# A change to a kernel

A Trainium2 kernel in raw Bass. Each change is traced through the code before it is run; then its result is given, and at the end why.

## The inputs

From the reference program:

~~~python
D_MODEL = 1024
BATCH = 1
SEQ = 1024
DEPTH = 1
CHUNK = 64
D_MIX = D_MODEL
A_WIDTH = 512
A_GROUPS = 4
A_GROUP_DIM = A_WIDTH // A_GROUPS
A_BLOCK = 128
B_HEADS = 8
B_HEAD_DIM = 64
B_WIDTH = B_HEADS * B_HEAD_DIM
B_KV_DIM = B_HEAD_DIM
IDX_HEADS = 8
IDX_DIM = 64
TOPK_MAX = 256
Q_BLOCK = 128
NORM_EPS = 1e-6
NEG = -1e30
IN_SIZES = (A_WIDTH, A_WIDTH, A_WIDTH,
            B_WIDTH, B_KV_DIM, B_KV_DIM, B_WIDTH,
            IDX_HEADS * IDX_DIM, IDX_DIM, IDX_HEADS)
D_IN = 3272
kernel_name = "hybrid_sgu_dsa_chunk_causal_block"
_drawn_inputs = setup_inputs
def setup_inputs(seed: int = 0) -> dict:
    key = jax.random.key(seed)
    ks = jax.random.split(key, 11)
    f32 = jnp.float32
    return {
        "x": jax.random.normal(ks[0], (BATCH, SEQ, D_MODEL), f32),
        "norm_gain": 1.0 + 0.02 * jax.random.normal(ks[1], (DEPTH, D_MODEL), f32),
        "w_in": jax.random.normal(ks[2], (DEPTH, D_MODEL, D_IN), f32) * D_MODEL ** -0.5,
        "sgu_norm_gain": 1.0 + 0.02 * jax.random.normal(ks[3], (DEPTH, A_WIDTH), f32),
        "sgu_w": jax.random.normal(ks[4], (DEPTH, A_GROUPS, A_BLOCK, A_BLOCK), f32) * A_BLOCK ** -0.5,
        "sgu_b": 1.0 + 0.1 * jax.random.normal(ks[5], (DEPTH, A_GROUPS, A_BLOCK), f32),
        "q_norm_gain": 1.0 + 0.02 * jax.random.normal(ks[6], (DEPTH, B_HEAD_DIM), f32),
        "k_norm_gain": 1.0 + 0.02 * jax.random.normal(ks[7], (DEPTH, B_HEAD_DIM), f32),
        "idx_k_norm_gain": 1.0 + 0.02 * jax.random.normal(ks[8], (DEPTH, IDX_DIM), f32),
        "branch_norm_gain": 1.0 + 0.02 * jax.random.normal(ks[9], (DEPTH, D_MIX), f32),
        "w_out": jax.random.normal(ks[10], (DEPTH, D_MIX, D_MODEL), f32) * D_MIX ** -0.5,
    }
def setup_inputs(seed=0):
    import zlib
    import numpy as np
    out = dict(_drawn_inputs(seed))
    spreads = {}
    factors = {'sgu_norm_gain': 8.0,
     'sgu_b': 2.994,
     'q_norm_gain': 8.0,
     'k_norm_gain': 8.0,
     'branch_norm_gain': 5.554}
    for name, (base, spread) in spreads.items():
        noise = np.random.default_rng([zlib.crc32(name.encode()), seed]).standard_normal(out[name].shape)
        drawn = base * np.exp(spread * noise) if base else spread * noise
        out[name] = __import__('jax').numpy.asarray(drawn.astype(out[name].dtype))
    for name, factor in factors.items():
        out[name] = (out[name] * factor).astype(out[name].dtype)
    return out
~~~

## The kernel

This version passes the check below. Parts that the changes do not touch are left out, as marked.

~~~python
from contextlib import ExitStack
import concourse.bass as bass
from concourse import mybir
F32 = mybir.dt.float32
F32R = mybir.dt.float32r
F16 = mybir.dt.float16
BF16 = mybir.dt.bfloat16
I32 = mybir.dt.int32
I8 = mybir.dt.int8
ALU = mybir.AluOpType
ACT = mybir.ActivationFunctionType
AX = mybir.AxisListType
P = 128
HALF = 64
BANK = 512
TOPK = 256
# ... lines 17 to 19 left out
def hybrid_block(nc, x, norm_gain, w_in, sgu_norm_gain, sgu_w, sgu_b, q_norm_gain, k_norm_gain,
                 idx_k_norm_gain, branch_norm_gain, w_out, out):
    _, S, D = x.shape
    T = S // P
    KB = D // P
    G = sgu_w.shape[1]
    H = 8
    DH = q_norm_gain.shape[1]
    A_W = G * P
    B_W = H * DH
# ... lines 30 to 40 left out
    KVI, IQ, BQ, AV, AU, AZ, BZ, O1, O2 = range(9)
# ... lines 42 to 47 left out
    ROUNDS_FROM = 2
    SPLIT = 5
    sc_off = {t: sum(keys(s) for s in range(T0, t)) for t in range(T0, T)}
    SC_COLS = sum(keys(t) for t in range(T0, T))
    ctx = ExitStack()
    with ctx:
        def psum(name, shape):
            return ctx.enter_context(nc.psum_tensor(name, shape, F32))
        def sem(name):
            return ctx.enter_context(nc.semaphore(name))
# ... lines 58 to 60 left out
        def place(name, shape, dt, at=None):
            n = size_of[dt]
            for s in shape[1:]:
                n *= s
            where = top[0] if at is None else at
            if at is None:
                top[0] = where + (n + 31) // 32 * 32
                assert top[0] <= nc.sbuf_usable_end, (name, top[0] - nc.sbuf_usable_end)
            return nc.alloc_sbuf_tensor_at(name, shape, dt, offset=where)
        w_hi = [place(f"w_hi{i}", [P, KB, BANK], F32R) for i in range(2)]
        w_lo = [place(f"w_lo{i}", [P, KB, BANK], F32R) for i in range(2)]
        NSTAGE = 3
        stage = place("stage", [P, NSTAGE, BANK], F32)
        mixT_hi = place("mixT_hi", [P, KB, P], F32R, at=top[0] - 4 * NSTAGE * BANK)
# ... lines 75 to 79 left out
        def place_x(name, shape, dt):
            n = size_of[dt]
            for s in shape[1:]:
                n *= s
            t = place(name, shape, dt, at=cur[0])
            cur[0] += (n + 31) // 32 * 32
            assert cur[0] <= end_x, name
            return t
        q_stack = [place_x(f"q_stack{i}", [P, H, P], F32R) for i in range(2)]
        probs = place_x("probs", [P, 2, S], F32)
        probsT_hi = place_x("probsT_hi", [P, T, 4, P], F32R)
        probsT_lo = place_x("probsT_lo", [P, T, 4, P], F32R)
# ... lines 92 to 98 stand in the diff
        qi_stack = [place(f"qi_stack{i}", [P, H, P], F32R, at=zone_y + 4096 * i) for i in range(2)]
        relu_sb = place("relu_sb", [P, 2, S], F32, at=zone_y + 8192)
        zone_s = top[0]
        score = place("score", [P, SC_COLS], F32)
        kvi_raw = place("kvi_raw", [P, KB, N0], F32, at=zone_s)
# ... lines 104 to 109 stand in the diff
        ki_ll = place("ki_ll", [P, S], F32R)
        v_hl = place("v_hl", [P, T, 2 * DH], F32R)
        negdist = place("negdist", [P, S], F16)
        near = place("near", [P, TOPK], F32)
        ident = place("ident", [P, P], F32)
        fold = place("fold", [P, DH], F32)
        nat = place("nat", [P, 2, BANK], F32)
        ysq = place("ysq", [P, B_W], F32, at=top[0] - 8 * BANK)
        yz = place("yz", [P, B_W], F32, at=top[0] - 4 * BANK)
# ... lines 119 to 163 left out
        ya_tmp = wT_sgu
        CONSTS = 16 * 9
        ps_proj = [psum(f"ps_proj{i}", [P, BANK]) for i in range(2)]
# ... lines 167 to 172 stand in the diff
        kvi_loaded = sem("kvi_loaded")
        stage_loaded = [sem(f"stage_loaded{i}") for i in range(NSTAGE)]
        g_in_loaded = sem("g_in_loaded")
# ... lines 176 to 182 left out
        w_lo_done = sem("w_lo_done")
# ... lines 184 to 224 left out
        q_step = sem("q_step")
        q_normed = sem("q_normed")
        mask_ready = sem("mask_ready")
        q_loaded = [sem(f"q_loaded{i}") for i in range(2)]
        z_loaded = [sem(f"z_loaded{i}") for i in range(2)]
        res_loaded = sem("res_loaded")
        qT_done = sem("qT_done")
        q_hi_done = sem("q_hi_done")
        q_lo_done = sem("q_lo_done")
        s_done = sem("s_done")
        max_done = sem("max_done")
        exp_done = sem("exp_done")
# ... lines 237 to 255 left out
        mixB_done = sem("mixB_done")
        mT_done = sem("mT_done")
        m_hi_done = sem("m_hi_done")
        m_lo_done = sem("m_lo_done")
        out_acc = sem("out_acc")
        out_ready = sem("out_ready")
        out_stored = sem("out_stored")
# ... lines 263 to 285 left out
        tp_slot = {key: n % 2 for n, key in enumerate(tp_plan)}
# ... lines 287 to 313 left out
        def _(sp):
# ... lines 315 to 328 left out
            def rows(t):
                return slice(P * t, P * (t + 1))
# ... lines 331 to 348 left out
            with nc.allow_non_contiguous_dma(reason="gains as columns, a few KiB"):
                sp.dma_start(g_out[:, :], col(branch_norm_gain[0], P)).then_inc(consts_loaded, 16)
                sp.dma_start(bias_s[:, :], sgu_b[0].rearrange("g i -> i g")).then_inc(consts_loaded, 16)
            sp.dma_start(vg_row[:, :], sgu_norm_gain[0].partition_broadcast(P)).then_inc(consts_loaded, 16)
            sp.dma_start(sgu_raw[:, :, :], sgu_w[0].rearrange("g i j -> i g j")).then_inc(sgu_loaded, 16)
# ... lines 354 to 361 left out
            def store_z(t):
                sp.wait_ge(proj_evac, unit(BZ, t) + 1)
                sp.dma_start(z_dram[P * t:P * (t + 1), :],
                             nat[:, unit(BZ, t) % 2, :]).then_inc(z_stored[t % 2], 16)
            def store_q(t):
                sp.wait_ge(q_normed, t + 1)
# ... lines 368 to 376 left out
            for c in (AU, AZ, BZ):
                for k in range(KB):
                    load_w(c, k)
                if c == AZ:
                    for i in range(2):
                        sp.wait_ge(q_stored[i], 16 * T // 2)
                    sp.wait_ge(vgain_done, T)
                    for t in range(2):
                        load_q(t)
            for t in range(T):
                if t == 0:
                    for k in range(NSTAGE):
                        load_w(O1, k)
                elif t + NSTAGE - 1 < KB:
                    load_w(O1, t + NSTAGE - 1)
                store_z(t)
            def load_z(t):
                if t >= 2:
# ... lines 395 to 406 stand in the diff
                sp.wait_ge(z_stored[i], 16 * T // 2)
            sp.wait_ge(proj_done, UNITS)
            for t in range(2):
                load_z(t)
            load_res(0)
            for k in range(NSTAGE, KB):
                load_w(O2, k)
            for t in range(T + 2):
                if t + 2 < T:
# ... lines 416 to 426 stand in the diff
            pool.wait_ge(setup_step, 1)
            pool.affine_select(out=ident[:, :], in_=ident[:, :], compare_op=ALU.not_equal, fill=1.0, base=0,
                               pattern=[[-1, P]], channel_multiplier=1).then_inc(ident_ready, 1)
            pool.wait_ge(ident_ready, 1)
            pool.tensor_tensor(fold[:, :], ident[:, 0:DH], ident[:, DH:P], ALU.add).then_inc(fold_ready, 1)
# ... lines 432 to 442 left out
            def scale_w(n):
                raw, _, _, k = w_block(n)
# ... lines 445 to 455 left out
            def split_w(n):
                raw, hi, lo, _ = w_block(n)
                pool.wait_ge(w_hi_done, n + 1)
                pool.tensor_tensor(lo, raw, hi.bitcast(F32), ALU.subtract).then_inc(w_lo_done, 1)
            def rstd_rows(t):
                pool.wait_ge(ss_done, t + 1)
                pool.tensor_scalar(rstd_x[:, t:t + 1], ss_x[:, t:t + 1], 1.0 / D, EPS, ALU.mult,
                                   ALU.add).then_inc(ms_ready, 1)
# ... lines 464 to 466 left out
            def k_rows(t):
                rows = kvi[:, t % 2, :]
                pool.wait_ge(proj_evac, unit(KVI, t) + 1)
                pool.tensor_copy(v_hl[:, t, 0:DH], rows[:, DH:NKV]).then_inc(kvi_used, 1)
# ... lines 471 to 473 left out
                pool.tensor_tensor(v_hl[:, t, DH:2 * DH], rows[:, DH:NKV], v_hl[:, t, 0:DH].bitcast(F32),
                                   ALU.subtract).then_inc(kvi_used, 1)
                pool.wait_ge(kstat_done, 2 * (t + 1))
                pool.tensor_scalar(krstd[:, t % 2, :], kstat[:, t % 2, 1:3], EPS, 1.0,
                                   ALU.add, ALU.mult).then_inc(kms_ready, 1)
# ... lines 479 to 499 left out
            def av(t):
                pool.wait_ge(vstat_done, t + 1)
                pool.tensor_scalar(vrstd[:, :], vstat[:, :, 1], EPS, 1.0, ALU.add, ALU.mult).then_inc(veps_done, 1)
# ... lines 503 to 509 left out
            def au_r(t):
                pool.wait_ge(ya_ms_done, t + 1)
                pool.tensor_scalar(ya_r[:, t, :], ya_ms[:, t, :], EPS, 1.0, ALU.add, ALU.mult).then_inc(ya_eps_done, 1)
                pool.wait_ge(ya_eps_done, t + 1)
                pool.tensor_tensor(ya_r[:, t, :], ya_r[:, t, :], nhalf[:, 0:G], ALU.pow).then_inc(ya_r_done, 1)
            def bq(t):
                rows = nat[:, unit(BQ, t) % 2, :]
# ... lines 517 to 519 left out
                pool.tensor_scalar(qr[:, :], qss[:, :], 1.0 / DH, EPS, ALU.mult, ALU.add).then_inc(q_step, 1)
# ... lines 521 to 541 left out
                    au_r(t - 1)
            au_r(T - 1)
            for c in (BZ, O1):
# ... lines 545 to 551 stand in the diff
            def finish_b(t):
                pool.wait_ge(y_half, 2 * (t + 1))
                pool.wait_ge(z_loaded[t % 2], 16 * (t // 2 + 1))
                if t >= 1:
                    pool.wait_ge(mixB_done, t)
                pool.tensor_tensor(yz[:, :], yb[:, t % 2, :], z_in[:, t % 2, :], ALU.mult).then_inc(y_gated, 1)
                pool.wait_ge(y_ss, t + 1)
                pool.tensor_scalar(yr[:, :], yss[:, :], 1.0 / DH, EPS, ALU.mult, ALU.add).then_inc(y_step, 1)
                pool.wait_ge(y_step, 2 * t + 1)
                pool.tensor_tensor(yr[:, :], yr[:, :], nhalf[:, :], ALU.pow).then_inc(y_step, 1)
            for k in range(KB):
                split_w(KB * O2 + k)
# ... lines 564 to 568 left out
        def _(act):
            with nc.allow_non_contiguous_dma(reason="a gain as columns, 4 KiB"):
                act.dma_start(g_in[:, :], norm_gain[0].rearrange("(k p) -> p k", p=P)).then_inc(g_in_loaded, 16)
            def hi_w(n):
                c, k = divmod(n, KB)
                act.wait_ge(w_scaled, n + 1)
                if k == 0 and c >= 2:
                    act.wait_ge(proj_done, T if c == 2 else unit(c - 1, 0))
                if c == KVI:
                    act.copy(w_hi[0][:, k, 0:N0], kvi_raw[:, k, :]).then_inc(w_hi_done, 1)
                else:
                    act.copy(w_hi[c % 2][:, k, :], stage[:, (n - KB) % NSTAGE, :]).then_inc(w_hi_done, 1)
# ... lines 581 to 586 left out
            def hi_x(t):
                act.wait_ge(xT_done, t + 1)
                act.copy(xT_hi[:, :, P * t:P * (t + 1)],
                         ps_lg[t % 2][:, :].rearrange("p (k s) -> p k s", k=KB)).then_inc(x_hi_done, 1)
# ... lines 591 to 719 left out
            def hi_q(t):
# ... lines 721 to 723 left out
                for odd in range(2):
                    half = slice(HALF * odd, HALF * (odd + 1))
                    act.activation(q_stack[t % 2][0:HALF, odd:H:2, :],
                                   ps_tp[tp_slot[("q", t)]][half, :].rearrange("p (h s) -> p h s", h=H // 2),
                                   ACT.Copy, scale=gq[half, 0:1]).then_inc(q_hi_done, 1)
            def exps(t, h):
                m = head_no(t, h)
                act.wait_ge(max_done, m + 1)
# ... lines 732 to 736 left out
            def hi_pT(t, h):
                m = head_no(t, h)
                for g in range(1 + (t >= 4)):
                    blocks = slice(4 * g, min(t + 1, 4 * g + 4))
# ... lines 741 to 744 left out
                    act.copy(probsT_hi[:, blocks, m % 4, :],
                             ps_tp[tp_slot[("p", t, h, g)]][:, 0:P * nb].rearrange("p (b s) -> p b s", b=nb)
                             ).then_inc(pT_hi_done, 1)
            def copy_yT(t, half):
                n = 2 * t + half
# ... lines 750 to 753 left out
            def y_square(t):
                act.wait_ge(y_half, 2 * (t + 1))
                if t > 0:
# ... lines 757 to 767 stand in the diff
                             ).then_inc(m_hi_done, 1)
            hi_q(0)
            exps(0, 0)
            for t in range(T):
                for h in range(H):
                    m = head_no(t, h)
                    if m + 1 < T * H:
                        exps(*divmod(m + 1, H))
# ... lines 776 to 778 left out
                        hi_q(t + 1)
                    if h == 0 and t > 0:
                        copy_yT(t - 1, 1)
# ... lines 782 to 789 stand in the diff
            y_square(T - 1)
            hi_mix(T - 1)
        @block.tensor
        def _(pe):
            issued = []
            def tp(key):
                assert tp_plan[len(issued)] == key
                if len(issued) >= 2:
                    pe.wait_ge(*tp_release(issued[-2]))
                issued.append(key)
                return ps_tp[tp_slot[key]]
            def xT(t):
# ... lines 802 to 804 left out
                for k in range(KB):
                    mm = pe.transpose(ps_lg[t % 2][:, P * k:P * (k + 1)], x_in[:, t % 4, P * k:P * (k + 1)],
                                      ident[:, :])
                mm.then_inc(xT_done, 1)
            def project(c, t, between=lambda k: None):
# ... lines 810 to 816 left out
                hi, lo = w_hi[c % 2], w_lo[c % 2]
                for k in range(KB):
                    between(k)
                    if first:
                        pe.wait_ge(w_lo_done, KB * c + k + 1)
                    rows = slice(P * t, P * (t + 1))
                    for i, (a, b) in enumerate(((xT_hi, hi), (xT_lo, hi), (xT_hi, lo))):
                        mm = pe.matmul(ps_proj[u % 2][:, 0:n], a[:, k, rows], b[:, k, 0:n],
                                       start=(k == 0 and i == 0), stop=(k == KB - 1 and i == 2))
                mm.then_inc(proj_done, 1)
            def kT(t):
                bank = tp(("k", t))
                for i in range(2):
                    pe.wait_ge(khat_done, 2 * t + i + 1)
                    mm = pe.transpose(bank[:, P * i:P * (i + 1)],
                                      khat[:, i, :, :].rearrange("p a d -> p (a d)"), ident[:, :])
                mm.then_inc(kT_done, 1)
            def four_pairs(bank, rows):
                for j in range(H // 2):
                    mm = pe.transpose(bank[:, P * j:P * (j + 1)], rows[:, P * j:P * (j + 1)], ident[:, :])
                return mm
            def qiT(t):
                pe.wait_ge(proj_evac, unit(IQ, t) + 1)
                four_pairs(tp(("qi", t)), nat[:, unit(IQ, t) % 2, :]).then_inc(qiT_done, 1)
# ... lines 841 to 904 left out
            def qT(t):
                pe.wait_ge(q_loaded[t % 2], 16 * (t // 2 + 1))
                four_pairs(tp(("q", t)), q_in[t % 2][:, :]).then_inc(qT_done, 1)
            def scores(t, h):
# ... lines 909 to 911 left out
                if m >= 2:
                    pe.wait_ge(max_done, m - 1)
                dot_keys(ps_lg[m % 2], q_stack[t % 2], h, k_hh, k_ll, keys(t)).then_inc(s_done, 1)
            def pT(t, h):
                m = head_no(t, h)
                pe.wait_ge(exp_done, m + 1)
                for g in range(1 + (t >= 4)):
                    bank = tp(("p", t, h, g))
                    for b in range(4 * g, min(t + 1, 4 * g + 4)):
                        mm = pe.transpose(bank[:, P * (b % 4):P * (b % 4 + 1)],
                                          probs[:, m % 2, P * b:P * (b + 1)], ident[:, :])
                    mm.then_inc(pT_done, 1)
            def pv(j):
# ... lines 925 to 932 left out
                for b in range(t + 1):
                    for i, part in enumerate((probsT_hi, probsT_lo)):
                        mm = pe.matmul(ps_pv[:, out_cols].rearrange("p (h s) -> p h s", h=2), v_hl[:, b, :],
                                       part[:, b, pair, :], start=(b == 0 and i == 0), stop=(b == t and i == 1))
                mm.then_inc(pv_done, 1)
            def turn_y(t, half):
                n = 2 * t + half
                pe.wait_ge(yT_copied, n + 1)
                bank = tp(("y", t, half))
                if n == 0:
                    pe.wait_ge(fold_ready, 1)
# ... lines 944 to 970 stand in the diff
            for c in (AZ, BZ):
                for t in range(T):
                    if (c, t) == (BZ, T - 1):
                        qT(0)
# ... lines 975 to 981 stand in the diff
                for h in range(H):
                    m = head_no(t, h)
# ... lines 984 to 990 stand in the diff
                    if m % 2 == 0 and m > 0:
                        pv(m // 2 - 1)
                    if h == YT_AT[0]:
                        turn_y(t, 0)
                    if h == YT_AT[1] and t > 0:
                        turn_y(t - 1, 1)
                    pT(t, h)
# ... lines 998 to 1009 stand in the diff
            def then(ins):
                steps[0] += 1
                ins.then_inc(dve_step, 1)
                dve.wait_ge(dve_step, steps[0])
            def lo_x(t):
                dve.wait_ge(x_hi_done, t + 1)
                rows = slice(P * t, P * (t + 1))
                dve.tensor_tensor(xT_lo[:, :, rows], ps_lg[t % 2][:, :].rearrange("p (k s) -> p k s", k=KB),
                                  xT_hi[:, :, rows].bitcast(F32), ALU.subtract).then_inc(x_lo_done, 1)
            def k_stats(t):
                rows = kvi[:, t % 2, :]
# ... lines 1021 to 1025 left out
                dve.tensor_tensor_reduce(bn_tmp, rows[:, 0:DH], rows[:, 0:DH], 1.0 / DH, 0.0, ALU.mult,
                                         ALU.add, kstat[:, t % 2, 2:3]).then_inc(kstat_done, 1)
            def k_norm(t):
                rows = kvi[:, t % 2, :]
# ... lines 1030 to 1035 left out
                dve.tensor_scalar(khat[:, 1, :, :], twice(rows[:, NKV:NKV + DH]), kstat[:, t % 2, 0:1],
                                  krstd[:, t % 2, 0:1], ALU.subtract, ALU.mult).then_inc(khat_done, 1)
            def lo_k(t):
                dve.wait_ge(k_hi_done, 2 * (t + 1))
                bank = ps_tp[tp_slot[("k", t)]]
                cols = slice(P * t, P * (t + 1))
                dve.scalar_tensor_tensor(out=k_ll[:, cols], in0=bank[:, 0:P], scalar=gk[:, 0:1],
                                         in1=k_hh[:, cols].bitcast(F32), op0=ALU.mult, op1=ALU.subtract)
                dve.scalar_tensor_tensor(out=ki_ll[:, cols], in0=bank[:, P:2 * P], scalar=gik[:, 0:1],
                                         in1=ki_hh[:, cols].bitcast(F32), op0=ALU.mult,
                                         op1=ALU.subtract).then_inc(k_lo_done, 1)
# ... lines 1047 to 1052 left out
            def lo_w(n):
                c, k = divmod(n, KB)
                dve.wait_ge(w_hi_done, n + 1)
                if c == KVI:
                    raw, hi, lo = kvi_raw[:, k, :], w_hi[0][:, k, 0:N0], w_lo[0][:, k, 0:N0]
                else:
                    raw, hi, lo = stage[:, k % NSTAGE, :], w_hi[c][:, k, :], w_lo[c][:, k, :]
                dve.tensor_tensor(lo, raw, hi.bitcast(F32), ALU.subtract).then_inc(w_lo_done, 1)
# ... lines 1061 to 1139 left out
            def step_last(b):
                dve.wait_ge(act_counted, (T - SPLIT) * (32 - b))
                for i, t in enumerate(range(SPLIT, T)):
                    last = too_few(b, sign_sum[:, i:i + 1], delta[:, t:t + 1], keys(t) - 2.0 * TOPK + 1.0,
                                   ALU.is_gt)
                then(last)
                settle(b, slice(SPLIT, T)).then_inc(cand_ready, 1)
                dve.wait_ge(cand_ready, 33 - b)
            def after_ties():
                last = slice(SPLIT, T)
# ... lines 1150 to 1155 left out
                then(dve.tensor_tensor(succ[:, last], succ[:, last], cand[:, last], ALU.bitwise_xor))
                then(dve.tensor_scalar(delta[:, last], cnt[:, last], TOPK - 0.5, -1.0, ALU.is_ge, ALU.mult))
                then(dve.tensor_tensor(succ[:, last], succ[:, last], delta[:, last], ALU.bitwise_and))
                then(dve.tensor_tensor(cand[:, last], cand[:, last], succ[:, last], ALU.bitwise_xor))
            def select(t):
                row = score[:, sc_off[t]:sc_off[t] + keys(t)]
                thr = cand_f[:, t:t + 1]
                n = keys(t)
                if selected[0]:
                    dve.wait_ge(mask_ready, selected[0])
# ... lines 1166 to 1178 stand in the diff
                rows = nat[:, unit(AV, t) % 2, :]
                dve.wait_ge(proj_evac, unit(AV, t) + 1)
                for g in range(G):
                    last = dve.bn_stats(bn6[:, g, :], rows[:, P * g:P * (g + 1)])
                then(last)
                if t > 0:
                    dve.wait_ge(vgain_done, t)
                for g in range(G):
                    last = dve.bn_aggr(vstat[:, g, :], bn6[:, g, :])
                last.then_inc(vstat_done, 1)
            def av_norm(t):
                rows = nat[:, unit(AV, t) % 2, :]
                dve.wait_ge(vstat_done, t + 1)
                for g in range(G):
                    cols = rows[:, P * g:P * (g + 1)]
                    last = dve.scalar_tensor_tensor(out=cols, in0=cols, scalar=vstat[:, g, 0:1],
                                                    in1=vg_row[:, P * g:P * (g + 1)],
                                                    op0=ALU.subtract, op1=ALU.mult)
                last.then_inc(vhat_done, 1)
            def gate(t):
                dve.wait_ge(sgu_done, t + 1)
                dve.tensor_tensor(y_a[:, t, :].rearrange("p (g c) -> p g c", g=G),
                                  ps_tp[tp_slot[("sgu", t)]][:, :].rearrange("p (g c) -> p g c", g=G),
                                  bias_s[:, :].unsqueeze(2).broadcast_to([P, G, P]),
                                  ALU.add).then_inc(gate_ready, 1)
            def ya_square(t):
                dve.wait_ge(ya_done, t + 1)
                for g in range(G):
                    cols = y_a[:, t, P * g:P * (g + 1)]
                    last = dve.tensor_tensor_reduce(ya_tmp[:, g, :], cols, cols, 1.0 / P, 0.0, ALU.mult, ALU.add,
                                                    ya_ms[:, t, g:g + 1])
                last.then_inc(ya_ms_done, 1)
            def mix_a(t):
                dve.wait_ge(proj_evac, unit(AZ, t) + 1)
                dve.wait_ge(ya_r_done, t + 1)
                for g in range(G):
                    cols = slice(P * g, P * (g + 1))
                    last = dve.scalar_tensor_tensor(out=y_a[:, t, cols], in0=y_a[:, t, cols],
                                                    scalar=ya_r[:, t, g:g + 1],
                                                    in1=nat[:, unit(AZ, t) % 2, cols],
                                                    op0=ALU.mult, op1=ALU.mult)
                last.then_inc(mixA_done, 1)
            def q_sums(t):
                dve.wait_ge(q_sq, t + 1)
                if t > 0:
                    dve.wait_ge(q_normed, t)
                dve.tensor_reduce(qss[:, :], q_sq_tmp.rearrange("p (h d) -> p h d", h=H), AX.X,
# ... lines 1226 to 1231 stand in the diff
                if last and work["last"]:
                    step_last(work["last"].pop(0))
# ... lines 1234 to 1240 stand in the diff
                    then(dve.memset(cand[:, :].bitcast(F32), 0.0))
                if t == 1:
                    sum_heads(T - 1)
                    dve.memset(delta[:, T - 1:T], 0).then_inc(cand_ready, 1)
                q_sums(t)
                background(True, t >= ROUNDS_FROM)
            for t in range(T):
# ... lines 1248 to 1251 left out
                background(True, True)
            for t in range(T):
                if t == 0:
                    gate(T - 1)
                ya_square(t)
                background(True, True)
# ... lines 1258 to 1265 stand in the diff
                    half = slice(HALF * odd, HALF * (odd + 1))
                    dve.scalar_tensor_tensor(
                        out=q_stack[t % 2][HALF:P, odd:H:2, :],
                        in0=ps_tp[tp_slot[("q", t)]][half, :].rearrange("p (h s) -> p h s", h=H // 2),
                        scalar=gq[half, 0:1], in1=q_stack[t % 2][0:HALF, odd:H:2, :].bitcast(F32),
                        op0=ALU.mult, op1=ALU.subtract).then_inc(q_lo_done, 1)
            def bias_max(t, h):
                m = head_no(t, h)
                dve.wait_ge(s_done, m + 1)
                if m >= 2:
                    dve.wait_ge(pT_done, group_no(*last_group(m - 2)) + 1)
                if t < T0:
                    d = near[:, TOPK - keys(t):TOPK]
                else:
                    if h == 0:
                        dve.wait_ge(mask_ready, t - T0 + 1)
                    d = score[:, sc_off[t]:sc_off[t] + keys(t)]
                dve.tensor_tensor_reduce(probs[:, m % 2, 0:keys(t)], ps_lg[m % 2][:, 0:keys(t)], d,
                                         -(2.0 ** -(h + 1)), BIG, ALU.add, ALU.min,
                                         negmax[:, t % 2, h:h + 1]).then_inc(max_done, 1)
            def lo_pT(t, h):
                m = head_no(t, h)
                for g in range(1 + (t >= 4)):
                    blocks = slice(4 * g, min(t + 1, 4 * g + 4))
                    nb = blocks.stop - blocks.start
                    dve.wait_ge(pT_hi_done, group_no(t, h, g) + 1)
                    dve.tensor_tensor(probsT_lo[:, blocks, m % 4, :],
                                      ps_tp[tp_slot[("p", t, h, g)]][:, 0:P * nb].rearrange(
                                          "p (b s) -> p b s", b=nb),
                                      probsT_hi[:, blocks, m % 4, :].bitcast(F32),
                                      ALU.subtract).then_inc(pT_lo_done, 1)
            def y_rows(t, half):
                n = 2 * t + half
                heads = slice(4 * half, 4 * half + 4)
                if half == 0 and t > 1:
                    dve.wait_ge(mT_done, 2 * (t - 1))
                rows = yb[:, t % 2, B_W // 2 * half:B_W // 2 * (half + 1)].rearrange("p (h d) -> p h d", h=4)
                dve.wait_ge(exp_done, H * t + 4 * (half + 1))
# ... lines 1304 to 1306 left out
                dve.tensor_tensor(rows, ps_tp[tp_slot[("y", t, half)]][:, 0:B_W // 2].rearrange(
                    "p (h d) -> p h d", h=4), rden[:, heads].unsqueeze(2).broadcast_to([P, 4, DH]),
                                  ALU.mult).then_inc(y_half, 1)
            def mix_b(t):
                dve.wait_ge(y_gated, t + 1)
                dve.wait_ge(y_step, 2 * (t + 1))
                dve.tensor_tensor(yb[:, t % 2, :].rearrange("p (h d) -> p h d", h=H),
                                  yz[:, :].rearrange("p (h d) -> p h d", h=H),
                                  yr[:, :].unsqueeze(2).broadcast_to([P, H, DH]), ALU.mult).then_inc(mixB_done, 1)
            def y_sums(t):
# ... lines 1317 to 1336 stand in the diff
            for t in range(T):
                for h in range(H):
# ... lines 1339 to 1348 stand in the diff
                        y_rows(t, 0)
# ... lines 1350 to 1372 stand in the diff
        "idx_k_norm_gain", "branch_norm_gain", "w_out"]
_OUTS = [((1, 1024, 1024), "float32")]
def kernel(**inputs):
# ... lines 1376 to 1381 left out
    for name in _INS:
        a = _np.ascontiguousarray(inputs[name])
        arrays[f"in_{name}_dram"] = a
        args.append(nc.dram_tensor(f"in_{name}_dram", a.shape, _mybir.dt.from_np(a.dtype), kind="ExternalInput").ap())
    for i, (shape, dtype) in enumerate(_OUTS):
        dt = _mybir.dt.from_np(_np.dtype(dtype))
        args.append(nc.dram_tensor(f"out_{i}_dram", shape, dt, kind="ExternalOutput").ap())
# ... lines 1389 to 1392 left out
~~~

## The check

Each version is built for the chip and then run in the instruction-level simulator with its race detector on. The run must end, and the outputs must be finite and agree with the reference within bounds. A version can fail by a data race, a semaphore race, a deadlock, NaN or inf, wrong values, a read of memory that it has not written, or a refusal by the build. The simulator fills memory that was never written with NaN and refuses most reads of bytes that still belong to an earlier tile. The race detector takes semaphore waits and drains, with what follows from them, as order. Queue order serves between TensorE's matmuls and transposes, except in the row-tile case below; on another engine it does not order a compute instruction's write after an earlier compute instruction's read, whatever the distance. It also counts as data races, when nothing orders them, two engines on one PSUM bank and 32-partition quadrant, reads included; two matmuls from different row tiles of one tiling mode into one bank and quadrant; and two Pool instructions in which different Q7 cores both read or both write the same 16 partitions, the cores being counted from each operand's start partition. A wait on an engine's compute instruction covers its earlier compute instructions. Most reads of SBUF or PSUM bytes last written under another tensor's name are refused, padding included.

## Change 1, to the kernel above

~~~diff
--- before.py
+++ after.py
@@ -92,7 +92,7 @@
         z_in = place_x("z_in", [P, 2, B_W], F32)
         mixT_lo = place_x("mixT_lo", [P, KB, P], F32R)
         yb = place_x("yb", [P, 2, B_W], F32)
-        res = place_x("res", [P, D], F32)
+        res = [place_x("res", [P, D], F32)] * (T - 1)
         zone_y = top[0]
         y_a = place("y_a", [P, T, A_W], F32)
         x_in = place("x_in", [P, 4, D], F32, at=zone_y)
@@ -104,6 +104,8 @@
         dist_i = place("dist_i", [P, S], I32, at=zone_s + 4 * KB * N0)
         sgu_raw = place("sgu_raw", [P, G, P], F32, at=zone_s + 4 * (KB * N0 + S))
         assert KB * N0 + S + G * P <= SC_COLS
+        res.append(place("res_last", [P, D], F32, at=zone_s))
+        assert D <= sc_off[5]
         k_hh = place("k_hh", [P, S], F32R)
         k_ll = place("k_ll", [P, S], F32R)
         ki_hh = place("ki_hh", [P, S], F32R)
@@ -167,6 +169,8 @@
         ps_tp = [psum(f"ps_tp{i}", [P, BANK]) for i in range(2)]
         ps_lg = [psum(f"ps_lg{i}", [P, S]) for i in range(2)]
         ps_out, ps_pv = ps_proj
+        def out_bank(t, n):
+            return ps_out[:, :] if t < T - 1 else ps_lg[0][:, BANK * n:BANK * (n + 1)]
         q_dram = nc.dram_tensor("q_scratch", (S, B_W), F32, kind="Internal").ap()
         z_dram = nc.dram_tensor("z_scratch", (S, B_W), F32, kind="Internal").ap()
         x_loaded = [sem(f"x_loaded{i}") for i in range(4)]
@@ -395,12 +399,14 @@
                     sp.wait_ge(y_gated, t - 1)
                 sp.dma_start(z_in[:, t % 2, :], z_dram[rows(t), :]).then_inc(z_loaded[t % 2], 16)
             def load_res(t):
-                if t >= 1:
+                if t == T - 1:
+                    sp.wait_ge(max_done, H * 5)
+                elif t >= 1:
                     sp.wait_ge(out_stored, 16 * t)
-                sp.dma_start(res[:, :], x[0, rows(t), :]).then_inc(res_loaded, 16)
+                sp.dma_start(res[t][:, :], x[0, rows(t), :]).then_inc(res_loaded, 16)
             def store_out(t):
                 sp.wait_ge(out_ready, 2 * (t + 1))
-                sp.dma_start(out[0, P * t:P * (t + 1), :], res[:, :]).then_inc(out_stored, 16)
+                sp.dma_start(out[0, rows(t), :], res[t][:, :]).then_inc(out_stored, 16)
             for k in range(NSTAGE):
                 load_w(O2, k)
             for i in range(2):
@@ -416,11 +422,17 @@
                     load_q(t + 2)
                 if 2 <= t + 1 < T:
                     load_z(t + 1)
-                if t >= 2:
+                if 2 <= t < T + 1:
                     store_out(t - 2)
-                if 1 <= t - 1 < T:
+                if 1 <= t - 1 < T - 1:
                     load_res(t - 1)
-            sp.wait_ge(out_stored, 16 * T)
+                if t == T - 1:
+                    load_res(T - 1)
+            for n in range(2):
+                cols = slice(BANK * n, BANK * (n + 1))
+                sp.wait_ge(out_ready, 2 * T - 1 + n)
+                sp.dma_start(out[0, rows(T - 1), cols], res[T - 1][:, cols]).then_inc(out_stored, 16)
+            sp.wait_ge(out_stored, 16 * (T + 1))
         @block.gpsimd
         def _(pool):
             pool.memset(ident[:, :], 0.0).then_inc(setup_step, 1)
@@ -545,7 +557,7 @@
                 for t in range(T):
                     split_w(KB * c + t)
                     scale_w(KB * c + t + 1)
-                    if (c, t) == (O1, ROUNDS_FROM + 1):
+                    if (c, t) == (O1, ROUNDS_FROM):
                         pool.wait_ge(succ_wanted, 1)
                         pool.tensor_tensor(succ[:, SPLIT:T], cand[:, SPLIT:T], delta[:, SPLIT:T],
                                            ALU.add).then_inc(succ_ready, 1)
@@ -757,11 +769,11 @@
                     act.wait_ge(y_ss, t)
                 act.activation(ysq[:, :], yb[:, t % 2, :], ACT.Square).then_inc(y_sq, 1)
             def hi_mix(t):
-                if t >= 1:
-                    act.wait_ge(out_acc, 2 * t)
-                else:
-                    act.wait_ge(w_lo_done, KB * (O2 + 1))
                 for g in range(2):
+                    if t == 0 and g == 0:
+                        act.wait_ge(w_lo_done, KB * (O2 + 1))
+                    elif t == T - 1 and g == 1 or 0 < t < T - 1:
+                        act.wait_ge(out_acc, 2 * t)
                     act.wait_ge(mT_done, 2 * t + g + 1)
                     act.copy(mixT_hi[:, 4 * g:4 * (g + 1), :],
                              ps_tp[tp_slot[("m", t, g)]][:, :].rearrange("p (k s) -> p k s", k=4)
@@ -782,8 +794,8 @@
                     if h == 4:
                         copy_yT(t, 0)
                     hi_pT(t, h)
-                    if t == 0:
-                        hi_w(KB * O2 + h)
+                    if 4 <= m < 4 + KB:
+                        hi_w(KB * O2 + m - 4)
                     if h == 2 and t > 0:
                         y_square(t - 1)
             copy_yT(T - 1, 1)
@@ -944,27 +956,30 @@
                 for h in range(4):
                     mm = pe.matmul(bank[:, DH * h:DH * (h + 1)], yT[:, h, :], fold[:, :], start=True, stop=True)
                 mm.then_inc(yT_done, 1)
-            def mT(t):
-                pe.wait_ge(mixB_done, t + 1)
-                for g, rows in enumerate((y_a[:, t, :], yb[:, t % 2, :])):
-                    bank = tp(("m", t, g))
-                    for j in range(4):
-                        mm = pe.transpose(bank[:, P * j:P * (j + 1)], rows[:, P * j:P * (j + 1)], ident[:, :])
-                    mm.then_inc(mT_done, 1)
+            def mT(t, g):
+                rows = y_a[:, t, :] if g == 0 else yb[:, t % 2, :]
+                if g == 1:
+                    pe.wait_ge(mixB_done, t + 1)
+                bank = tp(("m", t, g))
+                for j in range(4):
+                    mm = pe.transpose(bank[:, P * j:P * (j + 1)], rows[:, P * j:P * (j + 1)], ident[:, :])
+                mm.then_inc(mT_done, 1)
+            def out_block(t, n, k):
+                hi, lo = w_hi[(O1 + n) % 2], w_lo[(O1 + n) % 2]
+                for i, (a, b) in enumerate(((mixT_hi, hi), (mixT_lo, hi), (mixT_hi, lo))):
+                    mm = pe.matmul(out_bank(t, n), a[:, k, :], b[:, k, :],
+                                   start=(k == 0 and i == 0), stop=(k == KB - 1 and i == 2))
+                return mm
             def out_steps(t):
                 for n in range(2):
-                    c = O1 + n
-                    hi, lo = w_hi[c % 2], w_lo[c % 2]
                     for k in range(KB):
                         if k == 0:
                             pe.wait_ge(m_lo_done, 2 * t + 2)
                             if 2 * t + n > 0:
                                 pe.wait_ge(out_ready, 2 * t + n)
                             if t == 0:
-                                pe.wait_ge(w_lo_done, KB * (c + 1))
-                        for i, (a, b) in enumerate(((mixT_hi, hi), (mixT_lo, hi), (mixT_hi, lo))):
-                            mm = pe.matmul(ps_out[:, :], a[:, k, :], b[:, k, :],
-                                           start=(k == 0 and i == 0), stop=(k == KB - 1 and i == 2))
+                                pe.wait_ge(w_lo_done, KB * (O1 + n + 1))
+                        mm = out_block(t, n, k)
                         if k == KB - 1:
                             mm.then_inc(out_acc, 1)
                         yield
@@ -975,7 +990,7 @@
                     project(c, t)
             scores(0, 0)
             scores(0, 1)
-            STEPS = {7: 3, 0: 3, 1: 2, 2: 2, 3: 2, 4: 2, 5: 2, 6: 0}
+            STEPS = {7: 3, 0: 3, 1: 2, 2: 2, 3: 2, 4: 2, 5: 1, 6: 1}
             assert sum(STEPS.values()) == 2 * KB
             pending = iter(())
             for t in range(T):
@@ -984,7 +999,8 @@
                     for _ in range(STEPS[h]):
                         next(pending, None)
                     if h == MIX_AT and t > 0:
-                        mT(t - 1)
+                        mT(t - 1, 0)
+                        mT(t - 1, 1)
                         pending = out_steps(t - 1)
                     if h == Q_AT and t + 1 < T:
                         qT(t + 1)
@@ -998,12 +1014,21 @@
                     if m + 2 < T * H:
                         scores(*divmod(m + 2, H))
             pv(T * H // 2 - 1)
-            for _ in pending:
-                pass
-            turn_y(T - 1, 1)
-            mT(T - 1)
-            for _ in out_steps(T - 1):
-                pass
+            left = 2 * KB - STEPS[7]
+            for i in range(left):
+                if i == 2:
+                    turn_y(T - 1, 1)
+                if i == left - 4:
+                    mT(T - 1, 0)
+                next(pending)
+            mT(T - 1, 1)
+            for blocks in (range(4), range(4, KB)):
+                for n in range(2):
+                    for k in blocks:
+                        pe.wait_ge(m_lo_done, 2 * T - 1 + (k >= 4))
+                        last = out_block(T - 1, n, k)
+                    if k == KB - 1:
+                        last.then_inc(out_acc, 1)
         @block.vector
         def _(dve):
             steps = [0]
@@ -1166,13 +1191,18 @@
                 dve.wait_ge(tile_counted, counted[0])
                 selected[0] += 1
                 dve.tensor_scalar(gt[:, 0:n], row, thr, None, ALU.is_gt, ALU.add, accum_out=cnt[:, t:t + 1])
+                yield
                 then(dve.tensor_scalar(eq[:, 0:n], row, thr, None, ALU.is_equal))
                 then(dve.tensor_scalar(room[:, t:t + 1], cnt[:, t:t + 1], -1.0, float(TOPK), ALU.mult, ALU.add))
+                yield
                 then(dve.tensor_tensor_scan(rank[:, 0:n], eq[:, 0:n], eq[:, 0:n], 0.0, ALU.add, ALU.max))
+                yield
                 then(dve.scalar_tensor_tensor(out=eq[:, 0:n], in0=rank[:, 0:n], scalar=room[:, t:t + 1],
                                               in1=eq[:, 0:n], op0=ALU.is_le, op1=ALU.mult))
+                yield
                 then(dve.scalar_tensor_tensor(out=gt[:, 0:n], in0=gt[:, 0:n], scalar=-1.0, in1=eq[:, 0:n],
                                               op0=ALU.add, op1=ALU.add))
+                yield
                 dve.scalar_tensor_tensor(out=row, in0=gt[:, 0:n], scalar=-NEG, in1=negdist[:, S - n:S],
                                          op0=ALU.mult, op1=ALU.add).then_inc(mask_ready, 1)
             def av_stats(t):
@@ -1226,6 +1256,7 @@
                                   ALU.add).then_inc(q_ss, 1)
             work = {"first": list(range(31, -1, -1)), "last": list(range(31, -1, -1)),
                     "tiles": list(range(T0, T))}
+            LATE = 6
             def background(first, last):
                 if first and work["first"]:
                     step_first(work["first"].pop(0))
@@ -1234,7 +1265,8 @@
                     if not work["last"]:
                         after_ties()
                 if not work["first"] and work["tiles"] and (work["tiles"][0] < SPLIT or not work["last"]):
-                    select(work["tiles"].pop(0))
+                    for _ in select(work["tiles"].pop(0)):
+                        pass
             for t in range(T):
                 if t == 0:
                     sum_heads(T - 2)
@@ -1258,8 +1290,9 @@
             for t in range(T):
                 mix_a(t)
                 background(True, True)
-            for t in range(T):
+            while work["tiles"][0] < LATE:
                 background(True, True)
+            late = (step for t in range(LATE, T) for step in select(t))
             def lo_q(t):
                 for odd in range(2):
                     dve.wait_ge(q_hi_done, 2 * t + odd + 1)
@@ -1317,20 +1350,18 @@
                 dve.wait_ge(y_sq, t + 1)
                 dve.tensor_reduce(yss[:, :], ysq[:, :].rearrange("p (h d) -> p h d", h=H), AX.X,
                                   ALU.add).then_inc(y_ss, 1)
-            def lo_mix(t):
-                for g in range(2):
-                    dve.wait_ge(m_hi_done, 2 * t + g + 1)
-                    part = slice(4 * g, 4 * (g + 1))
-                    dve.tensor_tensor(mixT_lo[:, part, :],
-                                      ps_tp[tp_slot[("m", t, g)]][:, :].rearrange("p (k s) -> p k s", k=4),
-                                      mixT_hi[:, part, :].bitcast(F32),
-                                      ALU.subtract).then_inc(m_lo_done, 1)
+            def lo_mix(t, g):
+                dve.wait_ge(m_hi_done, 2 * t + g + 1)
+                part = slice(4 * g, 4 * (g + 1))
+                dve.tensor_tensor(mixT_lo[:, part, :],
+                                  ps_tp[tp_slot[("m", t, g)]][:, :].rearrange("p (k s) -> p k s", k=4),
+                                  mixT_hi[:, part, :].bitcast(F32), ALU.subtract).then_inc(m_lo_done, 1)
             def add_res(t, n):
                 dve.wait_ge(out_acc, 2 * t + n + 1)
                 if n == 0:
                     dve.wait_ge(res_loaded, 16 * (t + 1))
-                half = res[:, BANK * n:BANK * (n + 1)]
-                dve.tensor_tensor(half, ps_out[:, :], half, ALU.add).then_inc(out_ready, 1)
+                half = res[t][:, BANK * n:BANK * (n + 1)]
+                dve.tensor_tensor(half, out_bank(t, n), half, ALU.add).then_inc(out_ready, 1)
             lo_q(0)
             bias_max(0, 0)
             bias_max(0, 1)
@@ -1339,10 +1370,11 @@
                     m = head_no(t, h)
                     if h == 1 and t > 1:
                         add_res(t - 2, 0)
-                    if h == 5 and t > 1:
+                    if h == 6 and t > 1:
                         add_res(t - 2, 1)
                     if h == MIX_AT and t > 0:
-                        lo_mix(t - 1)
+                        lo_mix(t - 1, 0)
+                        lo_mix(t - 1, 1)
                     if h == Q_AT and t + 1 < T:
                         lo_q(t + 1)
                     if h == YT_AT[0]:
@@ -1350,23 +1382,23 @@
                     if h == YT_AT[1] and t > 0:
                         y_rows(t - 1, 1)
                     if m + 2 < T * H:
-                        for_tile, _ = divmod(m + 2, H)
-                        while work["tiles"] and work["tiles"][0] <= for_tile:
-                            background(True, True)
+                        if t < 4:
+                            bias_max(*divmod(m + 2, H))
+                    lo_pT(t, h)
+                    if t >= 4 and m + 2 < T * H:
                         bias_max(*divmod(m + 2, H))
-                    lo_pT(t, h)
                     if h == 2 and t > 0:
                         y_sums(t - 1)
                     if h == 4 and t > 0:
                         mix_b(t - 1)
-                    if work["tiles"]:
-                        background(True, True)
-            add_res(T - 2, 0)
-            add_res(T - 2, 1)
+                    next(late, None)
             y_rows(T - 1, 1)
             y_sums(T - 1)
+            add_res(T - 2, 0)
             mix_b(T - 1)
-            lo_mix(T - 1)
+            lo_mix(T - 1, 0)
+            add_res(T - 2, 1)
+            lo_mix(T - 1, 1)
             add_res(T - 1, 0)
             add_res(T - 1, 1)
 _INS = ["x", "norm_gain", "w_in", "sgu_norm_gain", "sgu_w", "sgu_b", "q_norm_gain", "k_norm_gain",
~~~

### Trace

1. The diff, hunk by hunk.
   - `res` becomes a list: one [P, D] tensor for t = 0..6, and `res_last` at `zone_s`, over the first 1024 columns of `score`.
   - `out_bank`: tile 7 accumulates in the two banks of `ps_lg[0]`; the others stay in `ps_out`.
   - SP: `load_res(7)` waits on `max_done`; `store_out` and `load_res` are rescheduled; tile 7 is stored in two halves on `out_stored`.
   - Pool: the `succ` add moves from (O1, 3) to (O1, 2).
   - ACT: new `out_acc` waits in `hi_mix`; `hi_w` of O2 moves to m = 4..11.
   - PE: `mT` is split by g, `out_block` is factored out, `STEPS` changes, and the tail is rewritten.
   - DVE: `select` becomes a generator, with tiles 6 and 7 run late; `lo_mix` is split; `add_res`, `bias_max` and the tail are reordered.

2. Does `res_last` land on live scores? `TOPK` is 256, so masked tiles begin at T0 = 2 with 384 keys. `sc_off` is 0, 384, 896 for tiles 2, 3, 4 and 1536 for tile 5. D = 1024 reaches into tile 4's row only, and the assert 1024 <= 1536 holds. The last printed reader of tile 4 is `bias_max(4, 7)`, m = 39, whose increment brings `max_done` to 40. `sp.wait_ge(max_done, H * 5)` is exactly 40, and the selects of tiles 2..4 are earlier on DVE. The later name reads only what the DMA wrote. Closed.

3. Stores. `store_out(t - 2)` runs for t = 2..8, so tiles 0..6, seven stores; the two halves make nine, and the last wait is 16 * 9 = 144. The halves wait for `out_ready` 15 and 16, the values after `add_res(7, 0)` and `add_res(7, 1)`. Only the full total is awaited after several stores are out. That agrees.

4. Loads of `res`. `load_res(0)` is issued before the loop. `if 1 <= t - 1 < T - 1` gives `load_res(1)` at t = 2, `load_res(3)` at t = 4, and `load_res(6)` at t = 7. In the same trip, `if t == T - 1: load_res(T - 1)` follows at once.
   - Load 1 waits for `out_stored` 16, so tile 0 has been added and stored, and load 0 was already awaited.
   - Load 3 waits for 48 in the same manner; load 6 waits for 96.
   - Load 7 no longer waits for `out_stored`; it waits only for `max_done` 40.

5. Can loads 6 and 7 be in flight together? Load 6 is held until stores 0..5 are done, and store 5 follows `add_res(5, 1)`, which DVE issues at t = 7, h = 6. By then DVE has passed `bias_max` of tile 4 long ago, so `max_done` is well over 40 and load 7's wait passes immediately. Nothing between the two DMAs waits on `res_loaded`. Both are in flight, each adding 16 to one semaphore standing at 96.

6. What does the consumer see? `add_res(6, 0)` does `dve.wait_ge(res_loaded, 16 * (t + 1))`, that is 112. With 96 from loads 0..5, the next 16 can come from load 6, from load 7, or from a mixture of their engines' increments. The Trainium skill's DMA page says completion is not FIFO per issuing engine and that two in-flight DMAs sharing one semaphore let a wait pass before the earlier one has landed; it advises a semaphore per in-flight slot. Does another wait order load 6 before that add? The `add_res(6, 0)` waits are `out_acc` 13 and this one; `out_acc` comes from PE, which never waits on `res_loaded`. Nothing closes it. The wait of 112 can be met by different increments, and `res[6]` may then be read while load 6 is still writing. For t = 7 the wait is 128, the total, which is sound.

7. Tail overwrite of `mixT_hi`. For t = 7, g = 0 the `out_acc` wait is gone. `left` = 16 - 3 = 13, provided `MIX_AT` starts the pending steps just before h = 7. At i = 9 twelve steps are done, so n = 1, k = 4..7 remain, and `mT(7, 0)` is queued after the readers of blocks 0..3. `mT_done` 15 covers those earlier PE instructions, and ACT writes blocks 0..3 only. The g = 1 half waits for `out_acc` 14. Closed.

8. Tail progress and PSUM. PE's n = 1 steps of tile 6 begin at i = 5 and need `out_ready` 13, from `add_res(6, 0)`, which DVE issues after `y_rows` and `y_sums`; these need `turn_y` at i = 2, already issued. `mix_b` precedes `lo_mix(7, 0)`, so `mT(7, 1)` gets `mixB_done` 8. `ps_lg[0]` last held scores m = 62, read before DVE reached `lo_mix(7, 0)`, which PE awaits through `m_lo_done` 15. The two interleaved groups sit in separate banks, so one `start` does not clear the other, as the skill's PSUM page describes the zero region. When DVE reads n = 0, PE writes the other bank. Closed.

9. Steady out steps. 3 + 3 + 2 = 8 finishes n = 0 at h = 1; 2 + 2 + 2 + 1 + 1 finishes n = 1 at h = 6, where `add_res(t - 2, 1)` now stands. PE issues the step at the head of h = 6, before anything DVE must do later. No cycle.

10. Late selects. Tiles 6 and 7 yield five times each; `late` is exhausted on the eleventh `next`, around m = 10, while `bias_max(6, 0)` is built at m = 46 and waits for `mask_ready` 5. The instructions placed between yields use other buffers, and the `then` waits remain. The `while` ends when tile 6 heads the list, two rounds and three selects later.

11. Moved `hi_w` of O2: the last is at m = 11, and Pool's `split_w` then `finish_b(0)` feed `mix_b(0)` at DVE m = 12. ACT's m = 11 needs only earlier work. SP's `load_w(O2, 7)` now frees around m = 8, before `load_q(2)`; this depends on `Q_AT`, which is left out, as are the ACT lines around the `succ` move. Neither decides.

12. Weighing. The printed lines leave one plain fault: `res_loaded` shared by loads 6 and 7 with an intermediate wait of 112. It is met on every schedule as an ambiguity between increments, while stale data or wrong sums would need unlucky timing. The forecast is a semaphore race at `add_res(6, 0)`, with a data race on `res` as the same fault's other face.

Verdict before the run: it fails with a semaphore race (chance of passing: 14 in 100).

### Result

The version failed with a semaphore race.

~~~text
SemaphoreRace: DVE (I-7756) waits for semaphore $167 res_loaded >= 112, which can be met by SP (I-378) (incremented it to 112) and also by SP (I-380) (incremented it to 128): on hardware the wait may pass after either.
~~~

## Trying a fix

Step 6 found this fault: the `>= 112` wait is DVE's in `add_res(6, 0)`; I-378 and I-380 match `load_res(6)` and `load_res(7)`. A repair must order the increment to 128 after the counted 112; SP can wait before issuing load 7.

~~~diff
--- before.py
+++ after.py
@@ -402,4 +402,5 @@
                 if t == T - 1:
                     sp.wait_ge(max_done, H * 5)
+                    sp.wait_ge(res_loaded, 16 * (T - 1))
                 elif t >= 1:
                     sp.wait_ge(out_stored, 16 * t)
~~~

SP now issues load 7 only after `res_loaded` reaches 112, which loads 0 to 6 alone can supply, so the increment to 128 follows every counted increment. Load 6 depends on nothing later in SP, so no cycle arises, and load 7 still precedes `store_out(6)`. The stores already wait on complete totals. The remaining risk is a second fault in the rewritten tail or in left-out lines; passing is likelier than not. Chance of passing: 80 in 100.

The patched version passed the check.

The pass confirms that no increment but those of loads 0 to 6 can meet 112; the patched version was not run on a chip. The patch cures the fault and keeps load 7's own buffer and its place ahead of `store_out(6)`. It gives up the overlap of loads 6 and 7. A separate semaphore for load 7, awaited in `add_res(7, 0)`, would keep that overlap. So a repair need not order the increment to 128 after the counted 112, as was said before the run. Ordering it after the wait itself is safe too, as the old wait for `out_stored` 112 did. The stores themselves wait for counts of `out_ready`, and 14 and 15 are not its total; they are safe because DVE raises it in order. The complete totals are those awaited on `out_stored`.

## Why change 1 failed

Before the change, load 7 waited for `out_stored` 112, so tile 6 had been added and stored before that load was issued. The deciding rule is the one in the Trainium skill's DMA page: two DMAs in flight on one semaphore can satisfy a wait before the earlier has landed. By that page a chip could be harmed too, since `res[6]` could be added while stale (not run).

The trace in hindsight. Steps 4 to 6 decided it.

Step 2 is false in "reaches into tile 4's row only": 1024 columns cover all 384 of tile 2, all 512 of tile 3 and the first 128 of tile 4's 640. Its conclusion stands, because `max_done` 40 follows every `bias_max` of tiles 2 to 4.

Step 7 assumed where `MIX_AT` stands, and step 11 rested on left-out lines. The patched version keeps that code, and its pass settles those doubts for the check only. The second face named in step 12, a data race on `res`, is gone there: a wait for 112 now means that load 6 has landed.

To carry over. When a change gives a DMA its own buffer and loosens the wait that kept it behind the previous load, check whether both loads can now be in flight on one semaphore while a consumer waits for a value below their joint total.
